# A change to a kernel

A Trainium2 kernel in raw Bass. Each change is traced through the code before it is run; then its result is given, and at the end why.

## The inputs

From the reference program:

~~~python
D_MODEL = 1024
BATCH = 1
SEQ = 256
DEPTH = 1
CHUNK = 64
RNN_WIDTH = 1024
RNN_BLOCKS = 16
RNN_BLOCK_DIM = RNN_WIDTH // RNN_BLOCKS
CONV_WIDTH = 4
LRU_C = 8.0
FOX_HEADS = 16
FOX_HEAD_DIM = 64
FOX_WIDTH = FOX_HEADS * FOX_HEAD_DIM
QUERY_BLOCK = 128
N_BRANCHES = 2
IN_COLS = 2 * RNN_WIDTH + 3 * FOX_WIDTH + FOX_HEADS + N_BRANCHES * D_MODEL
N_EXPERTS = 32
TOP_K = 4
D_FF = 1024
SWIGLU_LIMIT = 7.0
SWIGLU_ALPHA = 1.702
RMS_EPS = 1e-6
kernel_name = "hybrid_rglru_fox_moe_block"
_drawn_inputs = setup_inputs
def setup_inputs(seed: int = 0) -> dict:
    key = jax.random.key(seed)
    ks = jax.random.split(key, 24)
    f32 = jnp.float32
    nrm = lambda k, shape, scale: jax.random.normal(k, shape, f32) * scale
    u = jax.random.uniform(ks[9], (RNN_WIDTH,), f32, 0.9, 0.999)
    sig_l = u ** (1.0 / LRU_C)
    lru_lambda = jnp.log(sig_l) - jnp.log1p(-sig_l)
    return {
        "x": nrm(ks[0], (BATCH, SEQ, D_MODEL), 1.0),
        "g_mix": 1.0 + nrm(ks[1], (D_MODEL,), 0.02),
        "w_in": nrm(ks[2], (D_MODEL, IN_COLS), D_MODEL ** -0.5),
        "conv_w": nrm(ks[3], (CONV_WIDTH, RNN_WIDTH), CONV_WIDTH ** -0.5),
        "conv_b": nrm(ks[4], (RNN_WIDTH,), 0.01),
        "w_rg": nrm(ks[5], (RNN_BLOCKS, RNN_BLOCK_DIM, RNN_BLOCK_DIM), RNN_BLOCK_DIM ** -0.5),
        "b_rg": nrm(ks[6], (RNN_WIDTH,), 0.01),
        "w_ig": nrm(ks[7], (RNN_BLOCKS, RNN_BLOCK_DIM, RNN_BLOCK_DIM), RNN_BLOCK_DIM ** -0.5),
        "b_ig": nrm(ks[8], (RNN_WIDTH,), 0.01),
        "lru_lambda": lru_lambda,
        "b_f": 2.0 + nrm(ks[10], (FOX_HEADS,), 0.1),
        "w_lru_out": nrm(ks[11], (RNN_WIDTH, D_MODEL), RNN_WIDTH ** -0.5),
        "w_fox_out": nrm(ks[12], (FOX_WIDTH, D_MODEL), FOX_WIDTH ** -0.5),
        "w_o": nrm(ks[13], (D_MODEL, D_MODEL), D_MODEL ** -0.5),
        "g_ffn": 1.0 + nrm(ks[14], (D_MODEL,), 0.02),
        "w_router": nrm(ks[15], (D_MODEL, N_EXPERTS), D_MODEL ** -0.5),
        "b_router": nrm(ks[16], (N_EXPERTS,), 0.01),
        "w_gate_up": nrm(ks[17], (N_EXPERTS, D_MODEL, 2 * D_FF), D_MODEL ** -0.5),
        "b_gate_up": nrm(ks[18], (N_EXPERTS, 2 * D_FF), 0.01),
        "w_down": nrm(ks[19], (N_EXPERTS, D_FF, D_MODEL), D_FF ** -0.5),
        "b_down": nrm(ks[20], (N_EXPERTS, D_MODEL), 0.01),
        "g_final": 1.0 + nrm(ks[21], (D_MODEL,), 0.02),
    }
def setup_inputs(seed=0):
    import zlib
    import numpy as np
    out = dict(_drawn_inputs(seed))
    spreads = {}
    factors = {'b_rg': 26.616, 'b_ig': 25.74, 'b_gate_up': 8.0, 'b_down': 8.0, 'g_final': 20.972}
    for name, (base, spread) in spreads.items():
        noise = np.random.default_rng([zlib.crc32(name.encode()), seed]).standard_normal(out[name].shape)
        drawn = base * np.exp(spread * noise) if base else spread * noise
        out[name] = __import__('jax').numpy.asarray(drawn.astype(out[name].dtype))
    for name, factor in factors.items():
        out[name] = (out[name] * factor).astype(out[name].dtype)
    return out
~~~

## The kernel

This version passes the check below. Parts that the changes do not touch are left out, as marked.

~~~python
import math
from contextlib import ExitStack
import numpy as np
import concourse.bass as bass
from concourse import mybir
F32 = mybir.dt.float32
F32R = mybir.dt.float32r
I32 = mybir.dt.int32
ALU = mybir.AluOpType
ACT = mybir.ActivationFunctionType
AX = mybir.AxisListType
P = 128
S, D = 256, 1024
TT = S // P
KT = D // P
HEADS, HD = 16, 64
N_EXP, TOP_K, FF = 32, 4, 1024
# ... lines 18 to 23 left out
CC = 256
# ... lines 25 to 32 left out
C_LRU, C_K, C_Q, C_V, C_LG, C_GL, C_GF, C_WL, C_WF, C_WO = (4 * i for i in range(10))
MIX_CHUNKS = 40
W_IN_COL = {C_LRU: 0, C_K: 3072, C_Q: 2048, C_V: 4096, C_LG: 1024, C_GL: 5136, C_GF: 6160}
F_COL = 5120
assert MIX_CHUNKS % MIX_RING == 0
def together(e0):
    return [(e, c) for lo, hi in ((0, GU_CHUNKS), (GU_CHUNKS, EXP_CHUNKS)) for e in (e0, e0 + 1) for c in range(lo, hi)]
ORDER = together(0) + [(e, c) for e in range(2, N_EXP - 2) for c in range(EXP_CHUNKS)] + together(N_EXP - 2)
PLACE = {ec: q for q, ec in enumerate(ORDER)}
SCRATCH = 1024
# ... lines 43 to 49 stand in the diff
def plan():
    loads = [(h, 1, FIRST[h % N_PLACES]) for h in range(N_PLACES + SINGLES)]
    for turn, h in enumerate(range(N_PLACES + SINGLES, QUAD_FROM, 2)):
        loads.append((h, 2, PAIR_AT[(turn + SINGLES // 2) % len(PAIR_AT)]))
    for turn, h in enumerate(range(QUAD_FROM, ALL_CHUNKS, 4)):
        p = QUAD_AT[turn % len(QUAD_AT)]
        if h < QUAD_TO:
            loads.append((h, 4, p))
# ... lines 58 to 62 left out
LOADS = plan()
BY_HALVES = range(N_PLACES - 4, N_PLACES)
AFTER, COUNT, LOAD_OF, PLACE_OF, TOTAL = [], [], {}, {}, [0] * N_PLACES
_last = {}
for _i, (_h, _n, _p) in enumerate(LOADS):
    AFTER.append(max((_last.get(_p + _m, -1) for _m in range(_n))))
    TOTAL[_p] += 2 if _i in BY_HALVES else 1
    COUNT.append(TOTAL[_p])
    for _m in range(_n):
# ... lines 72 to 79 stand in the diff
def hybrid_block(nc, x, g_mix, w_in, conv_w, conv_b, w_rg, b_rg, w_ig, b_ig, lru_lambda, b_f,
                 w_lru_out, w_fox_out, w_o, g_ffn, w_router, b_router, w_gate_up, b_gate_up,
                 w_down, b_down, g_final, out):
    ctx = ExitStack()
    with ctx:
        def sb(name, shape, dt=F32):
            return ctx.enter_context(nc.sbuf_tensor(name, shape, dt))
        def bank(name):
# ... lines 88 to 90 left out
        def alias(name, shape, dt, at):
            return nc.alloc_sbuf_tensor_at(name, shape, dt, offset=at)
# ... lines 93 to 95 left out
        sb("slab", [P, slab_bytes // 4])
# ... lines 97 to 101 left out
        def room(name, n):
            sb(name, [P, n // 4])
            return nc.sbuf_base - n
        in_order = ["spare", "spare2", "spare3", "spare4", "spare5", "spare6", "spare7", "lg", "k", "v", "q", "att", "xc", "mix2",
# ... lines 106 to 109 left out
        mix = [alias(f"mix{i}", [P, CHUNK], F32, at) for i, at in enumerate(mix_at)]
        whi_at = [at[f"whi{i}"] for i in range(2)]
        w_hi = [alias(f"w_hi{i}", [P, KT, CC], F32R, at) for i, at in enumerate(whi_at)]
        w_lo = [alias(f"w_lo{i}", [P, KT, CC], F32R, at) for i, at in enumerate(mix_at)]
        k_at, lg_at, q_at, v_at, hl_at, xc_at, lp_at = (at[n] for n in ("k", "lg", "q", "v", "hl", "xc", "lp"))
        hh_at, x_at = take(), take()
        x_sb = alias("x_sb", [P, TT, D], F32, x_at)
        hT_hi = alias("hT_hi", [P, KT, S], F32R, hh_at)
        hT_lo = alias("hT_lo", [P, KT, S], F32R, hl_at)
        lru_pad = alias("lru_pad", [P, KT, S + CONV - 1], F32, lp_at)
        XC = alias("XC", [P, KT, S], F32, xc_at)
        r_at, i_at = at["r"], at["i"]
        R = alias("R", [P, KT, S], F32, r_at)
        I = alias("I", [P, KT, S], F32, i_at)
        y_hi = alias("y_hi", [P, KT, S], F32R, r_at)
        y_lo = alias("y_lo", [P, KT, S], F32R, i_at)
        LG = alias("LG", [P, KT, S], F32, lg_at)
        Q = alias("Q", [P, KT, S], F32, q_at)
        K = alias("K", [P, KT, S], F32, k_at)
        V = alias("V", [P, TT, D], F32, v_at)
        gl_at = take()
        GL = alias("GL", [P, KT, S], F32, gl_at)
        GF = alias("GF", [P, KT, S], F32, lp_at)
        probs_at = at["att"]
        L = alias("L", [P, 2, 3 * P], F32, probs_at)
        PT = alias("PT", [P, 2, 3 * P], F32, probs_at + 4 * 2 * 3 * P)
        bias_at = room("bias", 4 * 512)
        bias = [alias(f"bias{i}", [P, 3 * P], F32, b) for i, b in enumerate((bias_at, probs_at + 2 * 4 * 2 * 3 * P))]
        decay_rows = nc.dram_tensor("decay_rows", [HEADS, 3 * P], F32, kind="Internal").ap()
        ident = sb("ident", [P, P])
        pick = sb("pick", [P, N_EXP + 2])
        half_pick = sb("half_pick", [P, N_EXP, 2])
        rows = alias("rows", [NVEC, P], F32, bias_at + 4 * 3 * P)
        vec = sb("vec", [P, NVEC + KT])
        wr_at = room("wr_room", 4 * KT * N_EXP)
        wr = alias("wr", [P, KT, N_EXP], F32, wr_at)
        iota = sb("iota", [P, 2, SLOTS])
        stat = sb("stat", [P, 96])
        lam = sb("lam", [P, 5, KT])
        bf = sb("bf", [HEADS, 1])
        brt = sb("brt", [P, N_EXP])
        epsc = sb("epsc", [P, 1])
        flag = sb("flag", [1, 4])
        flag_i = sb("flag_i", [1, 1], I32)
        def flat(t):
            return t[:, :, :].rearrange("p a b -> p (a b)")
        gate_w = flat(GL)[:, 0:1024].rearrange("p (j o) -> p j o", j=KT)
        wf = flat(V)[:, 0:KT * 2 * HEADS].rearrange("p (k n) -> p k n", k=KT)
        f_parts = LG[:, 2, :]
        fz = flat(LG)[0:HEADS, 0:2048].rearrange("p (n s) -> p n s", n=8)
        cumf = fz[:, 7, :]
        hT32 = I
        mult = flat(lru_pad)[:, 0:2048].rearrange("p (j s) -> p j s", j=KT)
        xs = flat(K).rearrange("p (t d) -> p t d", t=TT)
        a_sq = flat(GL)[:, 0:2048].rearrange("p (j s) -> p j s", j=KT)
        mg = XC
        tmp = GL[:, 0:2, :]
        x2 = alias("x2", [P, TT, D], F32, hh_at)
        def as_read(t):
            return t.rearrange("q t (m i n) -> q t m i n", m=2, i=4)
        assert [place_at[p] for p in FIRST] == [at[n] for n in (
            "spare", "spare2", "spare3", "spare4", "spare5", "spare6", "spare7", "lg", "k", "v", "q", "att",
            "mix0", "hl", "mix1", "lp",
            "xc", "mix2", "mix3", "whi0", "r", "i", "whi1", "mix4")]
# ... lines 174 to 191 stand in the diff
        actT = gate.rearrange("p (j h s) -> p j h s", h=2, s=SLOTS)
        actT_late = flat(x_sb)[:, 512:1024].rearrange("p (j h s) -> p j h s", h=2, s=SLOTS)
        Y = flat(x_sb)[:, 1536:2048]
        actT_first = Y.rearrange("p (j h s) -> p j h s", h=2, s=SLOTS)
        Y_last = flat(GL)[:, 0:512]
        hg = flat(GL)[:, 0:1024].rearrange("p (k i s) -> p k i s", k=KT, i=2)
        selWT = flat(GL)[:, 1024:1536].rearrange("p (i n) -> p i n", i=2)
# ... lines 199 to 205 stand in the diff
        sq = [flat(GL)[:, 0:CC], flat(GL)[:, CC:2 * CC]]
        g2 = alias("g2", [2, 4 * P], F32, lg_at)
        gain = vec[:, V_GFFN:V_GFFN + KT].rearrange("p (i m) -> p m i", i=4)
        nothing = stat[:, 68:69]
        pj = [bank("pj0"), bank("pj1")]
        acc_pair = [ctx.enter_context(nc.psum_tensor(n, [P, 1024], F32)) for n in ("s", "pt")]
        ps, (pt, po) = ([both[:, 0:512], both[:, 512:1024]] for both in acc_pair)
        ga, gb = bank("ga"), bank("gb")
        ob = [po, ga]
        gate_banks = [ps, [ga, gb]]
        v_banks = [[pj[0], po], [pj[1], gb]]
        xT_bank = [ps[0], ps[1], pt, po]
        acc = [[ps[0], ps[1]], [pt, po]]
        sig_first, sig = ps[0], pj[0]
        quarter_bank = [ga, gb, ps[0], ps[1]]
        pos_at = [bank[:, 256:256 + N_EXP] for bank in (ga, pj[1])]
        mix_loaded = [sem(f"mix{i}_loaded") for i in range(MIX_RING)]
        loaded = [sem(f"slot{i}_loaded") for i in range(N_PLACES)]
        x_loaded = [sem(f"x{t}_loaded") for t in range(TT)]
        rows_loaded, gatew_loaded, small_loaded, late_loaded = (
            sem(n) for n in ("rows_loaded", "gatew_loaded", "small_loaded", "late_loaded"))
# ... lines 227 to 231 left out
        chunk_done = sem("chunk_done")
# ... lines 233 to 250 left out
        sumsq2, sumsq2_ready, rms2, combT_psum, combT_ready, h2T_psum, h2T_ready, router_psum, neg_top, exp_top, mask_ready, pos_psum = (
            sem(n) for n in ("sumsq2", "sumsq2_ready", "rms2", "combT_psum", "combT_ready", "h2T_psum", "h2T_ready", "router_psum", "neg_top",
# ... lines 253 to 256 left out
        sel_ready, selw_ready, onehot_ready, gathered, hga_ready, hgb_ready, gate_ready, up_ready, sig_ready, glu_ready, act_ready = (
            sem(n) for n in ("sel_ready", "selw_ready", "onehot_ready", "gathered", "hga_ready", "hgb_ready", "gate_ready",
                             "up_ready", "sig_ready", "glu_ready", "act_ready"))
        selw_transposed, selwt_ready, act_transposed, actT_ready, y_ready, scattered = (
            sem(n) for n in ("selw_transposed", "selwt_ready", "act_transposed", "actT_ready", "y_ready",
# ... lines 262 to 271 left out
        def mixer_chunk_src(c):
            g = c // 4 * 4
            if g == C_V:
                pair, half = divmod(c - g, 2)
                col = W_IN_COL[g] + pair * 2 * CC
                return w_in[half * D // 2:(half + 1) * D // 2, col:col + 2 * CC].rearrange("(k p) n -> p k n", p=P)
            if g in W_IN_COL:
                w, col = w_in, W_IN_COL[g] + (c - g) * CC
            else:
                w, col = {C_WL: w_lru_out, C_WF: w_fox_out, C_WO: w_o}[g], (c - g) * CC
            return w[:, col:col + CC].rearrange("(k p) n -> p k n", p=P)
        @block.sync
        def _(sp):
            for t in range(TT):
                sp.dma_start(x_sb[:, t, :], x[0, t * P:(t + 1) * P, :]).then_inc(x_loaded[t], 16)
# ... lines 287 to 293 left out
            free_after = {mix_at[i]: (lambda c=MIX_CHUNKS - MIX_RING + i: sp.wait_ge(chunk_done, c + 1)) for i in range(MIX_RING)}
# ... lines 295 to 301 left out
            free_after[hl_at] = lambda: sp.wait_ge(chunk_done, C_WF + 4)
            free_after[lp_at] = lambda: sp.wait_ge(merged_ready, 5)
            free_after[xc_at] = lambda: (sp.wait_ge(m_hi_ready, 5), sp.wait_ge(m_lo_ready, 5))
            free_after[whi_at[0]] = lambda: sp.wait_ge(chunk_done, MIX_CHUNKS - 1)
            def load_expert(load):
# ... lines 307 to 310 left out
                else:
                    sp.wait_ge(chunk_done, MIX_CHUNKS + AFTER[load] + 1)
                to = {1: slot, 2: pairs, 4: quads}[n][p]
# ... lines 314 to 318 left out
            def load_bias(head):
                if head >= 2:
                    sp.wait_ge(logits_ready, head - 1)
                sp.dma_start(bias[head % 2][:, :], decay_rows[head:head + 1, :].broadcast_to([P, 3 * P])).then_inc(bias_loaded[head % 2], 16)
            for c in range(MIX_CHUNKS):
                if c == 4:
# ... lines 325 to 329 left out
                    sp.dma_start(brt[:, :], b_router.rearrange("(a n) -> a n", a=1).broadcast_to([P, N_EXP])).then_inc(small_loaded, 16)
                if c in EARLY:
                    load_expert(EARLY[c])
                if c >= MIX_RING:
                    sp.wait_ge(chunk_done, c - MIX_RING + 1)
                if c == 0:
                    for part, landed in enumerate((first_front, mix_loaded[0])):
                        ks = slice(part * KT // 2, (part + 1) * KT // 2)
# ... lines 338 to 358 left out
            for q in range(4):
                sp.dma_start(bgu[q * N_EXP:(q + 1) * N_EXP, :], b_gate_up[:, q * 512:(q + 1) * 512]).then_inc(late_loaded, 16)
            for load in range(len(EARLY) + 1, BY_HALVES[0]):
                load_expert(load)
            for part in range(2):
                if part == 0:
                    sp.wait_ge(half_chunk, 3)
                else:
                    sp.wait_ge(chunk_done, MIX_CHUNKS)
                for load in BY_HALVES:
                    h, _, p = LOADS[load]
                    cols = slice(part * CHUNK // 2, (part + 1) * CHUNK // 2)
# ... lines 371 to 384 stand in the diff
            with sp.If(over > 0):
                sp.wait_ge(chunk_done, MIX_CHUNKS + ALL_CHUNKS)
                with sp.Fori(1, ROUNDS) as r:
                    with sp.Fori(0, N_EXP) as e:
                        for c in range(EXP_CHUNKS):
                            sp.wait_ge(chunk_done, r * ALL_CHUNKS + e * EXP_CHUNKS + (MIX_CHUNKS + c - EXP_CHUNKS + 1))
                            sp.dma_start(slot[spill + c][:, :], load_src(e, c, 1)).then_inc(loaded[spill + c], 16)
            sp.end_ifs()
            for n, (t, h) in enumerate(((0, 0), (0, 1), (1, 0))):
                sp.wait_ge(final_ready, n + 1)
                sp.dma_start(out[0, t * P:(t + 1) * P, h * 512:(h + 1) * 512],
                             yo[:, t, h * 512:(h + 1) * 512]).then_inc(out_stored, 16)
            sp.wait_ge(out_stored, 16 * TT * 2)
        @block.gpsimd
        def _(g):
# ... lines 400 to 404 left out
            link(g.memset(ident[:, :], 0.0))
            g.affine_select(out=ident[:, :], in_=ident[:, :], compare_op=ALU.not_equal, fill=1.0, base=0,
# ... lines 407 to 417 left out
            for b in range(4):
                block_rows = slice(b * N_EXP, (b + 1) * N_EXP)
# ... lines 420 to 443 left out
        def _(act):
# ... lines 445 to 457 left out
            link(act.activation(lru_pad[:, 0:4, 0:S], x_sb[:, 0, :].rearrange("p (a b) -> p a b", a=4), ACT.Square,
                                accum_out=stat[:, 0:1]))
            act.activation(stat[:, 2:3], stat[:, 0:1], ACT.Sqrt, scale=1.0 / D, bias=epsc[:, 0:1]).then_inc(rms_ready, 1)
            act.wait_ge(x_loaded[1], 16)
            link(act.activation(lru_pad[:, 4:6, 0:S], x_sb[:, 1, 0:512].rearrange("p (a b) -> p a b", a=2), ACT.Square,
                                accum_out=stat[:, 1:2]))
            act.wait_ge(tile1_scale, 1)
            act.activation(stat[:, 3:4], stat[:, 1:2], ACT.Sqrt, scale=1.0 / D, bias=stat[:, 7:8]).then_inc(rms_ready, 1)
            act.wait_ge(tile1_scale, 2)
            act.activation(xs[:, 1, 512:], x_sb[:, 1, 512:], ACT.Identity, scale=stat[:, 5:6]).then_inc(xs_rear, 1)
            def evac(c):
                g, j = c // 4 * 4, c % 4
                act.wait_ge(chunk_done, c + 1)
                src = pj[c % 2][:, :].rearrange("p (a s) -> p a s", a=2)
                if g == C_V:
                    if j % 2:
                        for t in range(TT):
                            act.activation(V[:, t, (j - 1) * CC:(j + 1) * CC], v_banks[j // 2][t][:, :], ACT.Identity).then_inc(act_evac, 1)
# ... lines 476 to 480 left out
                act.activation(dst, src, ACT.Identity).then_inc(act_evac, 1)
            def split(c):
                act.wait_ge(mix_loaded[c % MIX_RING], 16 * (c // MIX_RING + 1))
                if c >= 2:
                    act.wait_ge(chunk_done, c - 1)
                act.activation(w_hi[c % 2][:, :, :], mix[c % MIX_RING].rearrange("p (k n) -> p k n", k=KT),
                               ACT.Identity).then_inc(hi_ready, 1)
# ... lines 488 to 499 left out
            for b in range(4):
                if b == 2:
                    act.wait_ge(mix_loaded[0], 16)
                    act.activation(w_hi[0][:, KT // 2:, :], mix[0].rearrange("p (k n) -> p k n", k=KT)[:, KT // 2:, :],
                                   ACT.Identity).then_inc(first_hi_rear, 1)
# ... lines 505 to 510 left out
            for part, ready in enumerate((second_hi_front, hi_ready)):
                ks = slice(part * KT // 2, (part + 1) * KT // 2)
                act.activation(w_hi[1][:, ks, :], mix[1].rearrange("p (k n) -> p k n", k=KT)[:, ks, :], ACT.Identity).then_inc(ready, 1)
            split(2)
            act.wait_ge(chunk_done, 1)
            act.activation(lru_pad[:, 0, CONV - 1:], pj[0][:, 0:S], ACT.Identity)
            act.activation(lru_pad[:, 1, CONV - 1:], gb[:, 0:S], ACT.Identity).then_inc(act_evac, 1)
# ... lines 518 to 526 left out
            for c in range(KT):
                if c == 0:
                    act.wait_ge(f_psum, 1)
                    act.activation(f_parts, pt[:, 0:S], ACT.Identity).then_inc(f_parts_ready, 1)
# ... lines 531 to 550 left out
            for s in range(HEADS + 2):
# ... lines 552 to 566 left out
                if s % 2 == 0 and s >= 4:
                    j = s // 2 - 2
                    act.wait_ge(o_psum, 2 * j + 2)
                    act.activation(Q[:, j, :], ob[j % 2][:, 0:S], ACT.Identity).then_inc(o_evac, 1)
# ... lines 571 to 576 left out
                if s == 13:
                    act.wait_ge(ylru_ready, 1)
                    act.wait_ge(scans_done, 1)
                    act.activation(y_hi[:, :, :], XC[:, :, :], ACT.Identity).then_inc(y_hi_ready, 1)
# ... lines 581 to 583 left out
                if s == 16:
# ... lines 585 to 587 left out
                    act.activation(hT_hi[:, 0:6, :], Q[:, 0:6, :], ACT.Identity).then_inc(o_hi_ready, 1)
            act.wait_ge(o_psum, HEADS)
            act.activation(Q[:, KT - 1, :], ob[1][:, 0:S], ACT.Identity).then_inc(o_evac, 1)
            act.wait_ge(o_evac, KT)
            act.activation(hT_hi[:, 6:8, :], Q[:, 6:8, :], ACT.Identity).then_inc(o_hi_ready, 1)
# ... lines 593 to 595 left out
            for j in range(3):
                after_chunk(C_WF + j)
                act.wait_ge(chunk_done, C_WF + j + 1)
                act.wait_ge(merged_ready, j + 1)
                act.activation(y_hi[:, 2 * j:2 * j + 2, :], mg[:, 2 * j:2 * j + 2, :], ACT.Identity).then_inc(m_hi_ready, 1)
            for j in (KT - 2, KT - 1):
                act.wait_ge(merged_ready, j - 2)
                act.activation(y_hi[:, j, :], mg[:, j, :], ACT.Identity).then_inc(m_hi_ready, 1)
            after_chunk(C_WF + 3)
            for c in range(4):
                if C_WO + c + 2 < MIX_CHUNKS:
# ... lines 607 to 609 left out
                for t in range(TT):
# ... lines 611 to 616 left out
                    if c == 3:
                        act.wait_ge(h2T_psum, 3 + 2 * t)
                        act.activation(x_sb[:, :, 2 * CC + t * P:2 * CC + (t + 1) * P],
                                       acc[1][0][:, :].rearrange("p (a b) -> p a b", a=2)[:, :, t * P:(t + 1) * P],
                                       ACT.Identity).then_inc(h2T_ready, 1)
                        act.wait_ge(sumsq2_ready, t + 1)
                        act.activation(stat[:, 22 + t:23 + t], stat[:, 20 + t:21 + t], ACT.Sqrt, scale=1.0 / D,
                                       bias=epsc[:, 0:1]).then_inc(rms2, 1)
                if c == 2:
                    for half in range(2):
                        act.wait_ge(h2T_psum, half + 1)
                        act.activation(x_sb[:, :, half * CC:(half + 1) * CC], acc[0][half][:, :].rearrange("p (a b) -> p a b", a=2),
                                       ACT.Identity).then_inc(h2T_ready, 1)
# ... lines 630 to 632 left out
            act.activation(onehot[:, :, :].rearrange("p (i h) s -> p i h s", i=2),
                           half_pick[:, 0:2, :].unsqueeze(3).broadcast_to([P, 2, 2, SLOTS]), ACT.Identity).then_inc(onehot_ready, 1)
            act.wait_ge(table_sets, 1)
            act.activation(nothing, epsc[:, 0:1], ACT.Exp).then_inc(table_sets, 1)
            for t in range(TT):
                act.wait_ge(neg_top, t + 1)
                act.activation(expw[:, t, :], lg[:, t, TOP_K:], ACT.Exp, bias=stat[:, 30 + t:31 + t]).then_inc(exp_top, 1)
            act.wait_ge(vec_ready, 2)
            def hg_copy(p):
                act.wait_ge(gathered, p * 2 + 1)
                for k in range(KT // 2):
                    ins = act.activation(hg[:, k, :, :], ga[:, k * P:(k + 1) * P].rearrange("p (i s) -> p i s", i=2), ACT.Identity,
# ... lines 645 to 649 left out
            def actT_copy(n, to=actT, src=pj[0]):
                act.wait_ge(act_transposed, n + 1)
                act.activation(to, src[:, :].rearrange("p (j h s) -> p j h s", h=2, s=SLOTS), ACT.Identity).then_inc(actT_ready, 1)
            def selWT_copy(p, src=pj[1]):
                act.wait_ge(selw_transposed, p + 1)
                act.activation(selWT, src[:, :].rearrange("p (i n) -> p i n", i=2), ACT.Identity).then_inc(selwt_ready, 1)
            def Y_copy(n, chunks=None):
                act.wait_ge(chunk_done, n * EXP_CHUNKS + (MIX_CHUNKS + EXP_CHUNKS) if chunks is None else chunks)
                act.activation(Y, gb[:, :], ACT.Identity).then_inc(y_ready, 1)
            def first_copy(j, ready):
                for k in (2 * j, 2 * j + 1):
                    ins = act.activation(hg[:, k, :, :], quarter_bank[j][:, k % 2 * P:(k % 2 + 1) * P].rearrange("p (i s) -> p i s", i=2),
                                         ACT.Identity, scale=gain[:, k // 4, k % 4:k % 4 + 1])
# ... lines 663 to 674 left out
            Y_copy(0, MIX_CHUNKS + 2 * GU_CHUNKS + DN_CHUNKS)
            actT_copy(1)
            Y_copy(1)
            for n in range(2, N_EXP - 1):
                sigmoid_of(n)
                if n % 2 and n + 1 < N_EXP:
                    hg_copy(n // 2 + 1)
                if n == N_EXP - 2:
                    actT_copy(n, actT_late, gb)
                else:
                    actT_copy(n)
                if n % 2 == 0:
# ... lines 687 to 697 stand in the diff
            act.activation(Y, gb[:, :], ACT.Identity).then_inc(y_ready, 1)
            act.wait_ge(flag_ready, 1)
            over = act.value_load(flag_i[0:1, 0:1], min_val=0, max_val=1)
            with act.If(over > 0):
                with act.Fori(1, ROUNDS) as r:
                    with act.Fori(0, PAIRS) as p:
                        pair, n = r * PAIRS + p, r * N_EXP + p * 2
                        hg_copy(pair)
# ... lines 706 to 717 left out
            act.activation(junk[0][:, 0:512], acc[0][0][:, :], ACT.Square, accum_out=stat[:, 62:63]).then_inc(sumsq3, 1)
            act.wait_ge(scattered, TT * N_EXP - 1)
            act.activation(junk[0][:, 512:], acc[0][1][:, :], ACT.Square, accum_out=stat[:, 63:64]).then_inc(sumsq3, 1)
            act.wait_ge(sumsq3, 2)
            act.wait_ge(norm_part, 1)
            act.activation(stat[:, 64:65], stat[:, 63:64], ACT.Sqrt, scale=1.0 / D, bias=stat[:, 72:73]).then_inc(rms3, 1)
            act.wait_ge(bank_done, 2)
            act.activation(junk[0][:, 0:512], acc[1][0][:, :], ACT.Square, accum_out=stat[:, 74:75]).then_inc(sumsq3, 1)
            act.wait_ge(norm_part, 2)
            act.activation(junk[0][:, 512:], acc[1][1][:, :], ACT.Square, accum_out=stat[:, 75:76]).then_inc(sumsq3, 1)
            act.wait_ge(sumsq3, 4)
            act.wait_ge(norm_part, 3)
            act.activation(stat[:, 65:66], stat[:, 75:76], ACT.Sqrt, scale=1.0 / D, bias=stat[:, 73:74]).then_inc(rms3, 1)
            act.wait_ge(norm_part, 4)
            link(act.activation(yo[:, 1, 512:], yo[:, 1, 512:], ACT.Identity, scale=stat[:, 45:46]))
            act.dma_start(out[0, P:, 512:], yo[:, 1, 512:]).then_inc(out_stored, 16)
        @block.vector
        def _(dve):
# ... lines 736 to 746 left out
            link(v.tensor_tensor_reduce(out=flat(XC)[:, 0:512], in0=x_sb[:, 1, 512:], in1=x_sb[:, 1, 512:], scale=1.0, scalar=0.0,
                                        op0=ALU.mult, op1=ALU.add, accum_out=stat[:, 6:7]))
            v.tensor_scalar(stat[:, 7:8], stat[:, 6:7], 1.0 / D, RMS_EPS, ALU.mult, ALU.add).then_inc(tile1_scale, 1)
            dve.wait_ge(rms_ready, 1)
            link(v.reciprocal(stat[:, 4:5], stat[:, 2:3]))
            for half in range(2):
                cols = slice(half * 512, (half + 1) * 512)
                v.tensor_scalar(xs[:, 0, cols], x_sb[:, 0, cols], stat[:, 4:5], None, ALU.mult).then_inc(xs_ready, 1)
# ... lines 755 to 757 left out
            v.tensor_scalar(xs[:, 1, 0:512], x_sb[:, 1, 0:512], stat[:, 5:6], None, ALU.mult).then_inc(xs_ready, 1)
            dve.wait_ge(first_front, 16)
            v.tensor_copy(w_hi[0][:, 0:KT // 2, :], mix[0].rearrange("p (k n) -> p k n", k=KT)[:, 0:KT // 2, :]).then_inc(first_hi, 1)
            def split_lower(c):
# ... lines 762 to 764 left out
                for half, ready in ((slice(0, KT // 2), lo_front_ready), (slice(KT // 2, KT), lo_back_ready)):
# ... lines 766 to 842 left out
            v.tensor_tensor(wr_rows, wr_rows, gain.unsqueeze(3).broadcast_to([P, 2, 4, N_EXP]), ALU.mult).then_inc(wr_ready, 1)
# ... lines 844 to 857 left out
            def merge_lru(c):
                dve.wait_ge(branch_gates, 2)
                dve.wait_ge(chunk_done, C_WL + c + 1)
# ... lines 861 to 923 left out
            for c in range(3):
                dve.wait_ge(branch_gates, 3)
                dve.wait_ge(chunk_done, C_WF + c + 1)
# ... lines 927 to 935 left out
            for j in (KT - 2, KT - 1):
# ... lines 937 to 939 left out
                else:
                    dve.wait_ge(chunk_done, C_WF + 4)
# ... lines 942 to 947 left out
            def build_onehot(p):
                v.tensor_copy(onehot[:, :, :].rearrange("p (i h) s -> p i h s", i=2),
                              half_pick[:, bass.ds(p * 2, 2), :].unsqueeze(3).broadcast_to([P, 2, 2, SLOTS])).then_inc(onehot_ready, 1)
            split_lower(C_WO + 1)
            link(v.memset(lg[:, :, 0:TOP_K], BIG))
            for c in range(3):
                dve.wait_ge(chunk_done, C_WO + c + 1)
                v.tensor_tensor(strips(c).rearrange("q t i n -> q t n i"),
                                x_sb[:, :, c * CC:(c + 1) * CC].rearrange("q t (n i) -> q t n i", i=4),
                                pj[c % 2][:, :].rearrange("q (t n i) -> q t n i", t=TT, i=4), ALU.add).then_inc(dve_evac, 1)
                if C_WO + c + 2 < MIX_CHUNKS:
                    split_lower(C_WO + c + 2)
            def add_last(t):
                v.tensor_tensor(strips(3)[:, t, :, :].rearrange("q i n -> q n i"),
                                x_sb[:, t, 3 * CC:].rearrange("q (n i) -> q n i", i=4),
                                pj[1 - t][:, t * CC:(t + 1) * CC].rearrange("q (n i) -> q n i", i=4), ALU.add).then_inc(x2_last, 1)
            def copy_h2T(t):
                dve.wait_ge(h2T_psum, 4 + 2 * t)
                cols = slice(t * P, (t + 1) * P)
                v.tensor_copy(h2T_tail[:, :, cols], acc[1][1][:, :].rearrange("p (a b) -> p a b", a=2)[:, :, cols]).then_inc(h2T_last, 1)
# ... lines 968 to 978 left out
            def mask(t):
                link(v.match_replace(rep[:, t, :], top8[:, t, :], lg[:, t, :], -BIG))
                v.tensor_tensor(msk[:, t, :], rep[:, t, TOP_K:], lg[:, t, TOP_K:], ALU.not_equal).then_inc(mask_ready, 1)
            def negate_top(t):
                v.tensor_scalar(stat[:, 30 + t:31 + t], top8[:, t, TOP_K:TOP_K + 1], -1.0, None, ALU.mult).then_inc(neg_top, 1)
# ... lines 984 to 993 left out
            dve.wait_ge(chunk_done, MIX_CHUNKS)
# ... lines 995 to 998 left out
            def combine_weights():
# ... lines 1000 to 1003 left out
                v.tensor_tensor(comb, expw[:, :, :], stat[:, 34:36].unsqueeze(2).broadcast_to([P, TT, N_EXP]), ALU.mult).then_inc(comb_ready, 1)
# ... lines 1005 to 1019 left out
            def weigh_sel(p):
# ... lines 1021 to 1025 left out
                ins.then_inc(selw_ready, 1)
            def build_sel_at(p, marks):
# ... lines 1028 to 1031 left out
                v.tensor_tensor(sel.rearrange("p t i s -> p t (i s)"), sel.rearrange("p t i s -> p t (i s)"),
                                stat[:, 26:28].unsqueeze(2).broadcast_to([P, TT, P]), ALU.mult).then_inc(sel_ready, 1)
            def weigh_sel_at(p, marks):
# ... lines 1035 to 1044 left out
                ins.then_inc(selw_ready, 1)
            def hg_copy(p):
                dve.wait_ge(gathered, p * 2 + 2)
                v.tensor_tensor(hg[:, KT // 2:, :, :].rearrange("p i e s -> p i (e s)"),
                                gb[:, :].rearrange("p (i n) -> p i n", i=4),
                                gain[:, 1, :].unsqueeze(2).broadcast_to([P, KT // 2, P]), ALU.mult).then_inc(hgb_ready, 1)
            def glu_of(n, chunks=None, sig=sig):
                dve.wait_ge(chunk_done, n * EXP_CHUNKS + (MIX_CHUNKS + GU_CHUNKS) if chunks is None else chunks)
                v.tensor_scalar(gate, pj[0][:, :], LIMIT, None, ALU.min).then_inc(gate_ready, 1)
                v.tensor_scalar(up, pj[1][:, :], LIMIT, -LIMIT, ALU.min, ALU.max).then_inc(up_ready, 1)
# ... lines 1055 to 1072 left out
            def first_copy(j, ready):
                v.tensor_tensor(hg[:, 2 * j:2 * j + 2, :, :].rearrange("p k i s -> p k (i s)"),
                                quarter_bank[j][:, 0:2 * P].rearrange("p (k n) -> p k n", k=2),
                                gain[:, j // 2, j % 2 * 2:j % 2 * 2 + 2].unsqueeze(2).broadcast_to([P, 2, P]), ALU.mult).then_inc(ready, 1)
# ... lines 1077 to 1082 left out
            for n in range(N_EXP):
# ... lines 1084 to 1088 left out
                if n % 2 and p < PAIRS:
# ... lines 1090 to 1094 left out
                    dve.wait_ge(chunk_done, n * EXP_CHUNKS + (MIX_CHUNKS + GU_CHUNKS + 1))
                    build_onehot(p)
                if n == N_EXP - 1:
                    dve.wait_ge(chunk_done, MIX_CHUNKS + ALL_CHUNKS)
# ... lines 1099 to 1101 left out
            with dve.If(over > 0):
                with dve.Fori(1, ROUNDS) as r:
# ... lines 1104 to 1106 left out
                    with dve.Fori(0, PAIRS) as p:
# ... lines 1108 to 1110 left out
                        dve.wait_ge(chunk_done, n * EXP_CHUNKS + MIX_CHUNKS)
# ... lines 1112 to 1131 left out
            v.tensor_tensor(yo[:, 1, 512:], acc[1][1][:, :], gfin_b[:, 512:], ALU.mult).then_inc(norm_part, 1)
# ... lines 1133 to 1143 left out
        def _(pe):
            mm = nc.tensor.matmul
# ... lines 1146 to 1151 left out
            nc.tensor.transpose(gb[:, 0:KT], rows[V_GMIX:V_GMIX + KT, :], ident[0:KT, 0:KT]).then_inc(vec_psum, 1)
# ... lines 1153 to 1163 left out
            def transpose_vectors():
# ... lines 1165 to 1167 left out
                nc.tensor.transpose(ga[:, 0:NVEC], rows[0:NVEC, :], ident[0:NVEC, 0:NVEC]).then_inc(vec_psum, 1)
# ... lines 1169 to 1173 left out
            def v_chunk(c):
# ... lines 1175 to 1192 left out
                last.then_inc(chunk_done, 1)
            def chunk(c):
# ... lines 1195 to 1203 left out
                for a, k in order:
# ... lines 1205 to 1209 left out
                    for n, (w, x_) in enumerate(((w_hi[b], a_hi), (w_hi[b], a_lo), (w_lo[r], a_hi))):
# ... lines 1211 to 1215 left out
                        last = mm(to, lhs, rhs, start=(k == 0 and n == 0 and (a == 0 or c != C_WO)), stop=(k == KT - 1 and n == 2),
                                  skip_group_check=(c == C_WO))
                    if c == C_WF + 3 and (a, k) == (0, KT - 1):
                        last.then_inc(half_chunk, 1)
                last.then_inc(chunk_done, 1)
            def first_chunk():
# ... lines 1222 to 1254 left out
                last.then_inc(chunk_done, 1)
# ... lines 1256 to 1266 left out
            def sum_f_parts():
                pe.wait_ge(f_parts_ready, 1)
                pe.wait_ge(pick_ready, 1)
                mm(po[0:2 * HEADS, 0:S], pick[:, 0:2 * HEADS], f_parts, start=True, stop=True).then_inc(f_psum, 1)
# ... lines 1271 to 1345 left out
            def route(c, t):
                for k in (2 * c, 2 * c + 1):
                    last = mm((ga, gb)[t][:, 0:N_EXP], h2T_at(k)[:, t * P:(t + 1) * P], wr[:, k, :], start=(k == 0),
                              stop=(k == KT - 1))
                return last
            def last_chunk():
                b, r = (MIX_CHUNKS - 1) % 2, (MIX_CHUNKS - 1) % MIX_RING
                pe.wait_ge(lo_front_ready, MIX_CHUNKS)
                free_pj(MIX_CHUNKS - 1)
                for t in range(TT):
                    for k in range(KT):
                        if t == 0 and k == KT // 2:
                            pe.wait_ge(lo_back_ready, MIX_CHUNKS - 1)
                        if t == 0 and k == KT - 2:
                            pe.wait_ge(h2T_ready, 2)
                            route(0, 0)
                            route(1, 0)
# ... lines 1363 to 1365 left out
                        if t == 1 and k == KT - 1:
                            pe.wait_ge(h2T_ready, 3)
                            route(2, 0)
                            pe.wait_ge(h2T_last, 1)
                            route(3, 0).then_inc(router_psum, 1)
                        for n, (w, x_) in enumerate(((w_hi[b], y_hi), (w_hi[b], y_lo), (w_lo[r], y_hi))):
                            last = mm(pj[b - t][:, t * CC:(t + 1) * CC], x_[:, k, t * P:(t + 1) * P], w[:, k, :],
# ... lines 1373 to 1375 left out
                last.then_inc(chunk_done, 1)
# ... lines 1377 to 1386 left out
            route(0, 1)
            route(1, 1)
# ... lines 1389 to 1392 left out
            mm(pos_at[0], tri, msk[:, 0, :], start=True, stop=True).then_inc(pos_psum, 1)
            mm(pos_at[1], ones, msk[:, 0, :], start=True, stop=False)
            pe.wait_ge(h2T_ready, 4)
            route(2, 1)
            pe.wait_ge(h2T_last, 2)
            route(3, 1).then_inc(router_psum, 1)
            def transpose_max():
                pe.wait_ge(maxp_ready, 1)
                nc.tensor.transpose(po[0:1, 0:P], stat[:, 36:37], ident[:, :]).then_inc(maxT_psum, 1)
            def add_residual(t, h):
                mm(acc[t][h][:, :], ident[:, :], as_read(x2)[:, t, h, :, :].rearrange("q i n -> q n i"), start=False, stop=True,
                   skip_group_check=True)
            def gather_half(b):
                for k in range(b * KT // 2, (b + 1) * KT // 2):
                    for t in range(TT):
                        last = mm((ga, gb)[b][:, k % 4 * P:(k % 4 + 1) * P], x2[:, t, k * P:(k + 1) * P], sel[:, t, :, :],
                                  start=(t == 0), stop=(t == TT - 1))
                last.then_inc(gathered, 1)
            def gate_up_bias(i, start=True):
                for b in range(2):
                    half = slice(b * 2 * N_EXP, (b + 1) * 2 * N_EXP)
                    mm(pj[b][:, :], onehot[half, 2 * i:2 * i + 2, :].rearrange("p h s -> p (h s)"), bgu[half, :], start=start,
                       stop=False, skip_group_check=not start)
            def gate_up(i, chunk_at, pair=None, between=None):
                if pair != 0:
                    gate_up_bias(i)
                for c in range(GU_CHUNKS):
# ... lines 1420 to 1429 left out
                    if pair == 0 and c == 2:
                        pe.wait_ge(late_loaded, 64)
# ... lines 1432 to 1435 left out
                    for q in range(4):
                        h = SLOTS * (q % 2)
                        last = mm(pj[q // 2][h:h + SLOTS, :], hg[:, c, i, :], w[:, q * 512:(q + 1) * 512],
                                  start=(pair == 0 and c == 0), stop=(c == GU_CHUNKS - 1), skip_group_check=(pair == 0))
                    last.then_inc(chunk_done, 1)
            def transpose_selW(to=pj[1]):
                for i in range(2):
                    for t in range(TT):
                        last = nc.tensor.transpose(to[:, (i * TT + t) * P:(i * TT + t + 1) * P], selW[:, t, i, :], ident[:, :])
                last.then_inc(selw_transposed, 1)
            def transpose_act(to=pj[0]):
                for j in range(4):
                    last = nc.tensor.transpose(to[:, j * P:(j + 1) * P],
                                               up.rearrange("p (r i) -> p i r", i=4)[:, j, :], ident[:, :])
# ... lines 1450 to 1461 stand in the diff
                    for a in range(2):
                        f = 2 * c + a
                        if second_half and f == KT - 1:
                            second_half()
                        for q in range(2):
                            h = SLOTS * q
                            last = mm(to[h:h + SLOTS, :], actT[:, f % 4, f // 4, :],
                                      w[:, a * D + q * 512:a * D + (q + 1) * 512], start=(f == 0), stop=(f == KT - 1))
                    last.then_inc(chunk_done, 1)
            def scatter(i, t, first=False, Y=Y, signal=None):
                for q in range(2):
                    h = SLOTS * q
                    last = mm(acc[t][q][:, :], selWT[h:h + SLOTS, i, t * P:(t + 1) * P], Y[h:h + SLOTS, :],
                              start=first, stop=True, skip_group_check=True)
# ... lines 1476 to 1478 left out
            def gather_tile(j, t):
                for k in (2 * j, 2 * j + 1):
                    last = mm(quarter_bank[j][:, k % 2 * P:(k % 2 + 1) * P], x2[:, t, k * P:(k + 1) * P], sel[:, t, :, :],
                              start=(t == 0 and k % 2 == 0), stop=(t == TT - 1), skip_group_check=True)
# ... lines 1483 to 1488 left out
            mm(pos_at[1], tri, msk[:, 1, :], start=False, stop=True).then_inc(pos_psum, 1)
# ... lines 1490 to 1494 left out
            def chunk_of(n, c):
                h = PLACE[n, c]
                load = LOAD_OF[h]
                if h == LOADS[load][0]:
                    pe.wait_ge(loaded[PLACE_OF[h]], 16 * COUNT[load])
                first, n_halves, p = LOADS[load]
                return {1: slot, 2: pairs, 4: quads}[n_halves][p][:, bass.ts(h - first, CHUNK)]
            def early_transposes(c):
# ... lines 1503 to 1505 left out
                if c == 4:
                    pe.wait_ge(flag_ready, 1)
                    pe.wait_ge(selw_ready, 1)
# ... lines 1509 to 1522 left out
            pe.wait_ge(selwt_ready, 1)
# ... lines 1524 to 1527 left out
            down(1, lambda c: chunk_of(1, c))
            for n in range(2, N_EXP - 1):
                p, i = divmod(n, 2)
                def chunk_at(c):
                    return chunk_of(n, c)
                if i == 0:
                    pe.wait_ge(hga_ready, p)
# ... lines 1535 to 1542 stand in the diff
                        pe.wait_ge(sel_ready, p + 2)
                    else:
                        pe.wait_ge(y_ready, n)
                    gather_half(i)
                if i == 0:
                    pe.wait_ge(selw_ready, p + 1)
                    pe.wait_ge(up_ready, n + 1)
                    transpose_selW(ga if n == N_EXP - 2 else pj[1])
                pe.wait_ge(y_ready, n)
                scatter(1 - i, 0)
                pe.wait_ge(act_ready, n + 1)
                transpose_act(gb if n == N_EXP - 2 else pj[0])
                scatter(1 - i, 1)
                if n == N_EXP - 2:
                    break
# ... lines 1558 to 1570 stand in the diff
            pe.wait_ge(actT_ready, N_EXP - 1)
            pe.wait_ge(selwt_ready, PAIRS)
            down(0, lambda c: chunk_of(N_EXP - 2, c), actT_late, which=range(0, 2))
            pe.wait_ge(act_ready, N_EXP)
            transpose_act()
            down(0, lambda c: chunk_of(N_EXP - 2, c), actT_late, which=range(2, 4))
            pe.wait_ge(actT_ready, N_EXP)
            down(1, lambda c: chunk_of(N_EXP - 1, c), to=ga, which=range(0, 1))
# ... lines 1579 to 1586 left out
            with pe.If(over > 0):
                with pe.Fori(1, ROUNDS) as r:
                    with pe.Fori(0, PAIRS) as p:
# ... lines 1590 to 1596 left out
                        for i in range(2):
                            n = r * N_EXP + p * 2 + i
                            def chunk_at(c):
                                pe.wait_ge(loaded[spill + c], n * 16 + 16 * (TOTAL[spill + c] - N_EXP + 1))
                                return slot[spill + c][:, :]
                            gate_up(i, chunk_at)
                            pe.wait_ge(act_ready, n + 1)
                            if i == 0:
                                pe.wait_ge(selw_ready, pair + 1)
# ... lines 1606 to 1608 left out
                            pe.wait_ge(selwt_ready, pair + 1)
# ... lines 1610 to 1614 left out
_INS = ["x", "g_mix", "w_in", "conv_w", "conv_b", "w_rg", "b_rg", "w_ig", "b_ig", "lru_lambda", "b_f", "w_lru_out",
        "w_fox_out", "w_o", "g_ffn", "w_router", "b_router", "w_gate_up", "b_gate_up", "w_down", "b_down", "g_final"]
# ... lines 1617 to 1629 left out
~~~

## The check

Each version is built for the chip and then run in the instruction-level simulator with its race detector on. The run must end, and the outputs must be finite and agree with the reference within bounds. A version can fail by a data race, a semaphore race, a deadlock, NaN or inf, wrong values, a read of memory that it has not written, or a refusal by the build. The simulator fills memory that was never written with NaN and refuses most reads of bytes that still belong to an earlier tile.

## Change 1, to the kernel above

~~~diff
--- before.py
+++ after.py
@@ -43,7 +43,7 @@
 N_PLACES = 24
 PAIR_AT = [0, 2, 4, 6, 8, 10, 20, 22, 12, 14, 16, 18]
 SINGLES = 12
-QUAD_AT = [0, 4, 8, 20, 12]
+QUAD_AT = [0, 4, 8, 20, 12, 16]
 FIRST = [p + i for p in PAIR_AT for i in range(2)]
 COMB_AT = 16
 QUAD_FROM, QUAD_TO = EXP_CHUNKS * 8, EXP_CHUNKS * (N_EXP - 4)
@@ -72,8 +72,7 @@
         _last[_p + _m] = _h + _m
         LOAD_OF[_h + _m], PLACE_OF[_h + _m] = _i, _p + _m
 EARLY = {12: 0, 14: 1, 16: 2, 18: 3, 20: 4, 22: 5, 24: 6, 29: 7, 33: 8, 36: 9, 37: 10, 38: 11}
-IDLE_PLACES = range(16, 20)
-LAST_USE = max(h for h, p in PLACE_OF.items() if p in IDLE_PLACES)
+GFIN_PLACE, YO_PLACE = 0, 4
 BDN_LOAD = next(i for i, (h, _, _) in enumerate(LOADS) if h >= 12 * EXP_CHUNKS)
 NVEC = 72
 V_GMIX, V_CONVW, V_CONVB, V_BRG, V_BIG, V_LAM, V_GFFN = 0, 8, 40, 48, 56, 64, 72
@@ -174,18 +173,17 @@
         slot = [alias(f"slot{i}", [P, CHUNK], F32, p) for i, p in enumerate(place_at)]
         pairs = {i: alias(f"pair{i}", [P, 2 * CHUNK], F32, place_at[i]) for i in sorted({p for _, n, p in LOADS if n == 2})}
         quads = {i: alias(f"quad{i}", [P, 4 * CHUNK], F32, place_at[i]) for i in QUAD_AT}
-        spill = 0
-        yo = slot[IDLE_PLACES[1]].rearrange("p (t d) -> p t d", t=TT)
+        spill = 8
+        yo = slot[YO_PLACE].rearrange("p (t d) -> p t d", t=TT)
         h2T_tail = alias("h2T_tail", [P, 2, S], F32, gl_at + 4 * 512)
         def strips(c):
             return as_read(x2)[:, :, c // 2, :, c % 2 * 64:c % 2 * 64 + 64]
         def h2T_at(k):
             return x_sb[:, k % 2, k // 2 * S:(k // 2 + 1) * S] if k < KT - 2 else h2T_tail[:, k % 2, :]
         bgu = alias("bgu", [P, 512], F32, bias_at)
-        bdn = slot[IDLE_PLACES[2]][0:N_EXP, 0:D]
-        combT = slot[IDLE_PLACES[2]][0:N_EXP, D:D + S]
-        gfin_b = slot[IDLE_PLACES[0]][:, 0:D]
-        junk = [slot[IDLE_PLACES[0]][:, D:2 * D], yo[:, 1, :]]
+        combT = flat(x_sb)[:, 512:512 + S]
+        gfin_b = slot[GFIN_PLACE][:, 0:D]
+        junk = [slot[GFIN_PLACE][:, D:2 * D], yo[:, 1, :]]
         gate = flat(x_sb)[:, 0:512]
         selW = flat(x_sb)[:, 512:1024].rearrange("p (t i n) -> p t i n", t=TT, i=2)
         up = flat(x_sb)[:, 1024:1536]
@@ -199,7 +197,11 @@
         sel = flat(GL)[:, 1536:1792].rearrange("p (t i s) -> p t i s", t=TT, i=2)
         onehot = alias("onehot", [P, 4, SLOTS], F32, wr_at)
         EW = N_EXP + TOP_K
-        lg, rep, top8, msk, expw = (sb(n, [P, TT, w]) for n, w in (("lg", EW), ("rep", EW), ("top8", 8), ("msk", N_EXP), ("expw", N_EXP)))
+        widths = (("lg", EW), ("rep", EW), ("top8", 8), ("msk", N_EXP), ("expw", N_EXP))
+        route_at = room("route", sum(4 * TT * w for _, w in widths))
+        lg, rep, top8, msk, expw = (alias(n, [P, TT, w], F32, route_at + 4 * TT * sum(x for _, x in widths[:i]))
+                                    for i, (n, w) in enumerate(widths))
+        bdn = alias("bdn", [P, CC], F32, route_at)
         tri, ones = (alias(n, [P, P], F32, at)[:, :] for n, at in (("tri", gl_at + 4 * 1024), ("ones", gl_at + 4 * (1024 + P))))
         comb = flat(GL)[:, 1920:1920 + TT * N_EXP].rearrange("p (t e) -> p t e", t=TT)
         pos = flat(GL)[:, 1792:1792 + TT * N_EXP].rearrange("p (t e) -> p t e", t=TT)
@@ -371,14 +373,16 @@
                     sp.dma_start(slot[p][:, cols], load_src(*ORDER[h], 1)[:, cols]).then_inc(loaded[p], 16)
             for load in range(BY_HALVES[-1] + 1, len(LOADS) - 1):
                 if load == BDN_LOAD:
-                    sp.wait_ge(chunk_done, MIX_CHUNKS + LAST_USE + 1)
-                    sp.dma_start(bdn, b_down[:, :]).then_inc(late_loaded, 16)
+                    sp.wait_ge(selw_ready, 1)
+                    for g in range(4):
+                        sp.dma_start(bdn[g * N_EXP:(g + 1) * N_EXP, :], b_down[:, g * CC:(g + 1) * CC]).then_inc(late_loaded, 16)
                 load_expert(load)
             h, _, p = LOADS[-1]
             sp.wait_ge(chunk_done, MIX_CHUNKS + AFTER[-1] + 1)
             for part, landed in enumerate((loaded[p], end_loaded)):
                 cols = slice(part * CHUNK // 2, (part + 1) * CHUNK // 2)
                 sp.dma_start(slot[p][:, cols], load_src(*ORDER[h], 1)[:, cols]).then_inc(landed, 16)
+            sp.wait_ge(chunk_done, MIX_CHUNKS + max(_last[GFIN_PLACE], _last[GFIN_PLACE + 3]) + 1)
             sp.dma_start(gfin_b, g_final.rearrange("(a n) -> a n", a=1).broadcast_to([P, D])).then_inc(norm_loaded, 16)
             sp.wait_ge(flag_ready, 1)
             over = sp.value_load(flag_i[0:1, 0:1], min_val=0, max_val=1)
@@ -687,11 +691,11 @@
                     if n:
                         act.wait_ge(scattered, TT * n)
                     selWT_copy(n // 2, ga if n == N_EXP - 2 else pj[1])
+                if n == COMB_AT:
+                    act.wait_ge(combT_psum, 1)
+                    act.activation(combT, pj[1][:, 0:S], ACT.Identity).then_inc(combT_ready, 1)
                 if n < N_EXP - 2:
                     Y_copy(n)
-                if n == COMB_AT:
-                    act.wait_ge(combT_psum, 1)
-                    act.activation(combT, pj[0][0:N_EXP, 0:S], ACT.Identity).then_inc(combT_ready, 1)
             sigmoid_of(N_EXP - 1)
             actT_copy(N_EXP - 1)
             act.wait_ge(chunk_done, MIX_CHUNKS + ALL_CHUNKS - DN_CHUNKS)
@@ -1450,12 +1454,14 @@
                 last.then_inc(act_transposed, 1)
             def transpose_comb():
                 for t in range(TT):
-                    last = nc.tensor.transpose(pj[0][0:N_EXP, t * P:(t + 1) * P], comb[:, t, :], ident[:, :])
+                    last = mm(pj[1][:, t * P:(t + 1) * P], comb[:, t, :].unsqueeze(1).broadcast_to([P, 4, N_EXP]), ident[:, :],
+                              start=True, stop=True)
                 last.then_inc(combT_psum, 1)
-            def add_down_bias(t):
-                for h in range(2):
-                    mm(acc[t][h][:, :], combT[:, t * P:(t + 1) * P], bdn[:, h * 512:(h + 1) * 512], start=False, stop=True,
-                       skip_group_check=True)
+            def add_down_bias():
+                for t, g in ((0, 0), (0, 2), (1, 1), (1, 3), (0, 1), (0, 3), (1, 0), (1, 2)):
+                    rows_g = slice(g * N_EXP, (g + 1) * N_EXP)
+                    mm(acc[t][g // 2][:, g % 2 * CC:(g % 2 + 1) * CC], combT[rows_g, t * P:(t + 1) * P], bdn[rows_g, :],
+                       start=False, stop=True, skip_group_check=True)
             def down(i, chunk_at, actT=actT, to=gb, which=range(DN_CHUNKS), second_half=None):
                 for c in which:
                     w = chunk_at(GU_CHUNKS + c)
@@ -1535,8 +1541,6 @@
                     pe.wait_ge(onehot_ready, p + 1)
                 else:
                     pe.wait_ge(selwt_ready, p + 1)
-                if n == COMB_AT + 1:
-                    pe.wait_ge(combT_ready, 1)
                 gate_up(i, chunk_at, p if i == 0 else None)
                 if p + 1 < PAIRS:
                     if i == 0:
@@ -1558,13 +1562,14 @@
                 pe.wait_ge(actT_ready, n + 1)
                 if i == 1 and p + 1 < PAIRS:
                     pe.wait_ge(hgb_ready, p + 1)
+                if n == COMB_AT:
+                    pe.wait_ge(selwt_ready, p + 1)
+                    transpose_comb()
                 down(i, chunk_at)
                 if n == COMB_AT:
-                    transpose_comb()
-                if COMB_AT < n <= COMB_AT + TT:
-                    if n == COMB_AT + 1:
-                        pe.wait_ge(late_loaded, 80)
-                    add_down_bias(n - COMB_AT - 1)
+                    pe.wait_ge(late_loaded, 128)
+                    pe.wait_ge(combT_ready, 1)
+                    add_down_bias()
                 if 20 <= n < 20 + 2 * TT:
                     add_residual((n - 20) // 2, n % 2)
             gate_up(1, lambda c: chunk_of(N_EXP - 1, c))
~~~

### Trace

1. Hunks in order.
   - `QUAD_AT` gains 16, so places 16 to 19 carry quads.
   - `IDLE_PLACES` and `LAST_USE` go; `GFIN_PLACE, YO_PLACE = 0, 4`.
   - `spill` 0 to 8; `yo` to slot 4; `gfin_b` and `junk[0]` to slot 0; `combT` to `flat(x_sb)[:, 512:768]` on 128 partitions.
   - `lg, rep, top8, msk, expw` become aliases in room `route`; `bdn` becomes [128, 256] on the same bytes.
   - sync: the bdn load waits `selw_ready` 1 and is four DMAs; the gfin load gains a `chunk_done` wait.
   - ACT: the combT copy moves before `Y_copy` and reads pj[1].
   - PE: `transpose_comb` is two matmuls into pj[1]; `add_down_bias` is eight K=32 matmuls; both run at n=16, and the n=17 waits go.

2. Load plan. The 36 singles end at h=35. Pairs run h=36 to 94, 30 turns. Quads run from 96 (EXP_CHUNKS = 8+4 = 12) to 336, turns 0 to 59 over six places, the last at 16. Groups from 336 to 380 are turns 60 to 71, places 0,4,8,20,12,16 twice. The split inside them is left out. Each load takes `AFTER` from `_last` of the places it covers, so reuse of 16 is computed like the rest.

3. Do places 16 to 19 start with a different count? `BY_HALVES` is loads 20 to 23, and `FIRST[20..23]` is 16,17,18,19. `TOTAL[_p] += 2` covers the two half DMAs. A later quad adds 1 to `TOTAL[16]` and `chunk_of` waits `16 * COUNT[load]` on `PLACE_OF` of its first chunk. The counts agree.

4. Is slot 16 to 19 contiguous, as `quads[16]` needs? The assertion gives r, i, whi1, mix4 for 16 to 19. Each is 8192 bytes per partition. Pairs 16 and 18 already rely on r+i and whi1+mix4. The tail of `in_order` that joins i to whi1 is left out; the printed part follows place number. No printed line contradicts contiguity.

5. Slot 0 and slot 4 at the end. Last group on place 0 is turn 66, h=360..363; on place 4, turn 67, h=364..367. The gfin load waits `chunk_done` at MIX_CHUNKS+364, which is below MIX_CHUNKS+384, after every expert load was issued, so it is reachable. `junk[0]` and `yo` are written only around the final norm, after chunk 367. Spill uses slots 8 to 19 and leaves 0 and 4 alone. Its PE wait at n=32 is 16*(TOTAL+1). The last load's second half goes to `end_loaded`, so TOTAL's single count holds.

6. Route room bytes: widths 36+36+8+32+32 = 144, times 2 times 4 = 1152, as before in five tensors (288+288+64+256+256). `bdn` takes 1024, over lg, rep, top8, msk and half of expw. Are these dead at the load? Load `BDN_LOAD` is h=144, and sync has already waited `chunk_done` past places last used near h=120. By then `selw_ready` 1 holds. `comb` was made from `expw`, the PE's msk matmuls fed `pos`, and `lg` fed `exp_top`; all precede the first weighted selection. Whether an overflow round rereads msk is in lines left out.

7. Can the PE's `wait_ge(late_loaded, 64)` be met by a bdn DMA in place of a bgu one? The total is 64 from bgu plus 64 from bdn, 128. The bdn DMAs are issued after loads whose `chunk_done` waits exceed MIX_CHUNKS+100, while the wait at pair 0, c==2 precedes the third expert chunk. The wait is passed before the first bdn increment, and 128 needs all eight.

8. `transpose_comb`. lhsT is `comb[:, t, :]` broadcast to [128, 4, 32], so M=128; rhs is ident. Output row g*32+e, column token = comb[token, e]. Four equal copies, fp32, in SBUF. A step-0 dim inside the partition is expressible. The Trainium skill does not say that a stationary operand must be 2-D. `start=True` for t=1 clears bits, not the data of t=0, and nothing accumulates there.

9. pj[1] at n=16. `transpose_selW` writes it; ACT's `selWT_copy(8)` reads it. PE waits `selwt_ready` 9 before the new matmuls. ACT reaches that copy after `scattered` 32; the scatters of expert 15 precede `transpose_comb` in PE order, so 32 arrives. ACT then waits `combT_psum` and copies; `combT_ready` is awaited by PE before `add_down_bias`, hence before `gate_up(17)` writes pj[1]. ACT's `Y_copy(16)` waits for down(16), which PE issues before waiting for `combT_ready`. No cycle.

10. combT lies on selW (512:1024). ACT's write follows `combT_psum`, which follows the PE reads of selW. Who writes selW next? `weigh_sel(9)` on DVE, with its waits left out. PE needs it at n=18, since it waits `selw_ready` p+1 at n=2p. Odd trips prepare p. If it comes after `glu_of(17)`, that waits for the gate-up chunks of n=17, issued after `add_down_bias(...)`. `hg_copy(9)` waits `gathered` 20, also after it. The exact place cannot be read; the printed structure favours safety.

11. `add_down_bias` values. acc columns are natural order: `add_residual` undoes the strip layout. Slice g holds b_down columns g*256..+255, sent to `acc[t][g // 2]` columns `g % 2 * CC`. All eight (t,g) appear once. `start=False` adds where bits were set by the first scatters.

12. Row tiles. Each bank gets two row tiles: acc[0][0] tiles 0 and 1, acc[0][1] 2 and 3, acc[1][0] 1 and 0, acc[1][1] 3 and 2. The Trainium skill's PSUM page says different row tiles in one bank at one time collide. Order: (0,0),(0,2),(1,1),(1,3) hit four banks with tiles 0,2,1,3. (0,1) needs tile 1, busy with (1,1), and the TensorE page states matmuls start and end in program order, so (0,0) has ended. (0,3) likewise follows (1,3). (1,0) starts after (0,1), which followed (1,1); (1,2) starts after (0,3), which followed (1,3). No overlap. Start partitions 0/32/64/96 match in both operands and are legal tile rows.

13. Neighbours: before it `down` writes gb with full K, after it `gate_up(17)` writes pj. Nothing else touches acc banks until the norm. The removed n=17 waits reappear at n=16 as 128 and `combT_ready`.

14. Forecast: no printed line yields a failure. The riskiest new access is combT in selW's bytes, closed before by `combT_psum` and after, as far as printed, by the chunk wait in `glu_of`; next is two row tiles per acc bank, kept apart by the (t,g) order. The change should pass.

Verdict before the run: it passes the check (chance of passing: 77 in 100).

### Result

The version was refused by the build.

~~~text
AssertionError: matmul: the stationary operand (lhsT) lowers to [[2048, 128], [0, 4], [1, 32]], which must be a [K, M] pattern with exactly one free dimension (got 3 dims including the partition dim); slice or rearrange lhsT so its free dims merge (the compiler back end: "RHS AP can only have one free dimension")
  line 1632, in kernel: hybrid_block(nc, *args, out)
  line 1147, in hybrid_block: @block.tensor
  line 1567, in _: transpose_comb()
  line 1457, in transpose_comb: last = mm(pj[1][:, t * P:(t + 1) * P], comb[:, t, :].unsqueeze(1).broadcast_to([P, 4, N_EXP]), ident[:, :],
~~~

## Trying a fix

The build refuses the stationary operand of the new `transpose_comb`. `comb[:, t, :].unsqueeze(1).broadcast_to([P, 4, N_EXP])` lowers to [2048, 128], the 128 partitions at the row length of `GL`, then [0, 4], the repeat, and [1, 32], the experts. Step 0 and step 1 cannot merge, so two free dimensions remain where `lhsT` may have one. The change set this off by asking one matmul for all four copies; its `add_down_bias` slices both stationary and moving operands plainly and does not share the slip. A repair must still put `comb` transposed at partitions 0, 32, 64 and 96 of `pj[1]`, for the four row groups of `bdn`. Four matmuls per token tile, each with `comb[:, t, :]` stationary and its own 32 output partitions, do this without another buffer or semaphore.

~~~diff
--- before.py
+++ after.py
@@ -1455,6 +1455,7 @@
             def transpose_comb():
                 for t in range(TT):
-                    last = mm(pj[1][:, t * P:(t + 1) * P], comb[:, t, :].unsqueeze(1).broadcast_to([P, 4, N_EXP]), ident[:, :],
-                              start=True, stop=True)
+                    for g in range(4):
+                        last = mm(pj[1][g * N_EXP:(g + 1) * N_EXP, t * P:(t + 1) * P], comb[:, t, :], ident[:, :],
+                                  start=True, stop=True)
                 last.then_inc(combT_psum, 1)
             def add_down_bias():
~~~

Each `lhsT` is now [128, 32] with one free dimension, and the eight matmuls fill all 128 partitions and 256 columns of `pj[1]`. Each `start=True` touches only its own quadrant's bits, and nothing accumulates there. `combT_psum` still rises once, on the last matmul. The remaining risk is a fault that the build error hid: `combT` over `selW`, `bdn` over the routing tiles, or the reused places. The trace found those orders sound where printed. Chance of passing: 77 in 100.

The patched version failed with a data race.

~~~text
PsumBankConflict: PSUM bank conflict (core 0): PE WRITE(s) and the earlier PE WRITE(s) both use PSUM bank 2, partitions 0-31, and nothing orders them: the earlier instruction is PE instruction #3215 and engine PE is only synchronized with PE instructions through #3198. PSUM collision: two Tensor Engine matmuls from different row tiles (stationary operands at SBUF partitions 0 and 32, tiling mode 32x128) write the same PSUM bank quadrant (partitions 0-127 and 0-127) without ordering. The PE array runs different row tiles of one tiling mode concurrently; on trn2 this is NRT error 1004 (PSUM_COLLISION) at 4 or more fp32 columns per matmul and silently wrong sums at 1-2 columns. Order the two with a semaphore wait, or put them on different banks. (neuron-cc's scheduler fences such pairs, in a pass concourse does not run; Tile serializes the accesses to each PSUM bank.)
[cut]
~~~

### A second try, on top of the first

The first fault is gone: the build accepts `transpose_comb`, and a second fault that it hid now shows. PE instruction #3215, row tile 0, and a later one, row tile 32, both write bank 2. PE is synchronized only through #3198, the last matmul that `combT_ready` covers; `down` then issues 16, so #3215 is (t, g) = (0, 0), writing `acc[0][0]` as (0, 1) does. Step 12 relied on issue order to keep them apart, which does not order different row tiles. The new `add_down_bias` brought this in, and every `acc` bank has such a pair. Within either four of its list the banks differ. A repair can put a completion wait between the fours; one after them also separates the scatter that follows. `combT_psum` can carry both, since `combT_ready` places these increments after ACT's wait.

~~~diff
--- before.py
+++ after.py
@@ -1460,8 +1460,11 @@
                 last.then_inc(combT_psum, 1)
             def add_down_bias():
-                for t, g in ((0, 0), (0, 2), (1, 1), (1, 3), (0, 1), (0, 3), (1, 0), (1, 2)):
-                    rows_g = slice(g * N_EXP, (g + 1) * N_EXP)
-                    mm(acc[t][g // 2][:, g % 2 * CC:(g % 2 + 1) * CC], combT[rows_g, t * P:(t + 1) * P], bdn[rows_g, :],
-                       start=False, stop=True, skip_group_check=True)
+                for turn, parts in enumerate((((0, 0), (0, 2), (1, 1), (1, 3)), ((0, 1), (0, 3), (1, 0), (1, 2)))):
+                    for t, g in parts:
+                        rows_g = slice(g * N_EXP, (g + 1) * N_EXP)
+                        last = mm(acc[t][g // 2][:, g % 2 * CC:(g % 2 + 1) * CC], combT[rows_g, t * P:(t + 1) * P], bdn[rows_g, :],
+                                  start=False, stop=True, skip_group_check=True)
+                    last.then_inc(combT_psum, 1)
+                    pe.wait_ge(combT_psum, turn + 2)
             def down(i, chunk_at, actT=actT, to=gb, which=range(DN_CHUNKS), second_half=None):
                 for c in which:
~~~

Matmuls complete in issue order, so the increment on the fourth covers its whole group, and each group writes four different banks. The counts run 1, 2, 3, and each wait follows its own increment, so it cannot deadlock. ACT's wait for 1 precedes the extra increments through `combT_ready`. What remains is a later fault, above all the next `weigh_sel` over `combT` in bytes whose waits are left out, or the end-of-kernel reuse of slots 0 and 4. Chance of passing: 80 in 100.

The patched version passed the check.

The run confirms both repairs for the check: single-free-dim stationary operands, and completion waits in `add_down_bias`; it was not made on a chip. The patch cures the faults and keeps the four row groups. PE gives up overlap between the two fours, and between the second four and what follows. The wait after the second four was not tested alone, so its need is not proven. The order of `weigh_sel` against `combT` still rests on left-out lines.

## Why change 1 failed

Two rules decide. Outside `perf_mode=DoubleRow`, a matmul's stationary operand must lower to exactly one free dimension, its free dims merged, as the build states for this one. The old `transpose_comb` passed `comb[:, t, :]` unrepeated to a transpose and kept it.

The second rule is that two row tiles of one tiling mode may not write one PSUM bank quadrant without ordering, as the Trainium skill's PSUM page and the second message have it. The old `add_down_bias` read `combT` and `bdn` at partitions 0 to 31 only, so all its matmuls used row tile 0.

On a chip. The build refuses this version, so no program exists and nothing reaches a chip.

The trace in hindsight. Step 8 went wrong. It wrote "A step-0 dim inside the partition is expressible" and took the absence of a known rule as permission. Expressible in a tensor pattern is not the same as accepted as lhsT. The printed code gave a hint: `onehot[half, 2 * i:2 * i + 2, :].rearrange("p h s -> p (h s)")` is flattened for the stationary side, while the moving operand `sel[:, t, :, :]` keeps more dims.

Step 12 is also wrong, and the second run shows it. Starting and ending in program order does not stop overlap: (0,1) can stream while earlier matmuls drain, so "(0,0) has ended" does not follow. Step 14 repeats the slip with "kept apart by the (t,g) order". The patched version puts a wait on `combT_psum` between the fours.

Step 13 has a false sentence too: "Nothing else touches acc banks until the norm". The trips after n=16 call `scatter(1 - i, 0)` and `scatter(1 - i, 1)`, and those with n from 20 to 23 call `add_residual`; all of these add into `acc[t][...]`. It is no part of either failure.

To carry over. When a matmul's stationary operand gains a broadcast or a second free dim, lower its pattern by hand and check that the free dims merge into one, since a step-0 dim ahead of a longer run never does. For two row tiles of one tiling mode that write one PSUM bank quadrant, ask for a completion wait between them, not in-order start and end, or put them on different banks.
